# A change to a kernel

A Trainium2 kernel in raw Bass. Each change is traced through the code before it is run; then its result is given, and at the end why.

## The inputs

From the reference program:

~~~python
D_MODEL = 1024
BATCH = 1
SEQ = 512
DEPTH = 1
HEAD_DIM = 64
N_ATTN_HEADS = 8
N_HGRN_HEADS = 8
ATTN_WIDTH = N_ATTN_HEADS * HEAD_DIM
HGRN_WIDTH = N_HGRN_HEADS * HEAD_DIM
MIX_WIDTH = ATTN_WIDTH + HGRN_WIDTH
IN_PROJ_WIDTH = 3 * ATTN_WIDTH + 4 * HGRN_WIDTH
DILATED_CONFIGS = ((128, 1), (512, 4), (2048, 16))
ATTN_BLOCK = 128
HGRN_CHUNK = 32
N_GROUPS = 4
EXPERTS_PER_GROUP = 8
N_EXPERTS = N_GROUPS * EXPERTS_PER_GROUP
EXPERT_TOP_K = 2
D_EXPERT = 512
MOE_BLOCK = 128
EPS = 1e-6
DEPTH_2 = 2
GRID_W = 64
CTX_LEN = 256
N_EVEN = (DEPTH_2 + 1) // 2
N_ODD = DEPTH_2 // 2
D_FF = 4 * D_MODEL
N_MOD = 6
F32 = jnp.float32
MLA_HEADS = 8
MLA_NOPE = 64
MLA_ROPE = 32
MLA_V = 64
MLA_QK = MLA_NOPE + MLA_ROPE
MLA_Q_RANK = 3 * D_MODEL // 8
MLA_KV_RANK = D_MODEL // 4
ROPE_THETA = 10000.0
Q_BLOCK = 128
GLA_HEADS = 4
GLA_DK = 64
GLA_DV = 128
GLA_GATE_RANK = 16
GLA_GATE_NORM = 16.0
GLA_CHUNK = 64
GDN_HEADS = 8
GDN_DK = 64
GDN_DV = 128
GDN_CONV = 3
GDN_CHUNK = 64
def setup_inputs(seed=0):
    out = dict(first_inputs(seed))
    for name, value in second_inputs(seed + 1).items():
        if name != "x":
            out[name + "_2"] = value
    return out
def setup_inputs(seed=0):
    import zlib
    import numpy as np
    out = dict(_drawn_inputs(seed))
    spreads = {}
    factors = {'b_group': 4.838,
     'b_router': 4.939,
     'norm1_w_2': 2.678,
     'mla_q_norm_2': 8.0,
     'mla_w_uq_2': 3.189,
     'mla_kv_norm_2': 8.0,
     'gla_gate_bias_2': 8.0,
     'gla_o_norm_2': 7.632,
     'gdn_o_norm_2': 27.261,
     'norm2_w_2': 5.972}
    for name, (base, spread) in spreads.items():
        noise = np.random.default_rng([zlib.crc32(name.encode()), seed]).standard_normal(out[name].shape)
        drawn = base * np.exp(spread * noise) if base else spread * noise
        out[name] = jnp.asarray(drawn.astype(out[name].dtype))
    for name, factor in factors.items():
        out[name] = (out[name] * factor).astype(out[name].dtype)
    return out
~~~

## The kernel

This version passes the check below. Parts that the changes do not touch are left out, as marked.

~~~python
from contextlib import ExitStack
import numpy as np
import concourse.bass as bass
from concourse import mybir
class Parts:
    pass
P = 128
D = 1024
KT = D // P
S = 512
CTX = 256
TT = S + CTX
BANK = 512
# ... lines 14 to 19 left out
VEC_ROWS = [("norm1_g", 8), ("attn_norm_g", 4), ("hgrn_gamma", 8), ("hgrn_norm_g", 4), ("norm2_g", 8),
# ... lines 21 to 38 left out
def constants():
# ... lines 40 to 50 left out
    mult = ((dist >= 0) & (dist <= 128)) * 1.0 + ((dist >= 0) & (dist % 4 == 0)) + ((dist >= 0) & (dist % 16 == 0))
# ... lines 52 to 56 left out
    row, col = (t // 64).astype(np.float32), (t % 64).astype(np.float32)
    ang = np.stack([row[None, :] * inv[:, None].astype(np.float32), col[None, :] * inv[:, None].astype(np.float32)])
# ... lines 59 to 84 left out
def setup(nc, ctx, d):
    E = Parts()
    E.nc, E.d = nc, d
    E.ps = ctx.enter_context(nc.psum_tensor("ps", [P, 8 * BANK], FP))
    E.bank = lambda b, w=BANK, p=P: E.ps[0:p, b * BANK:b * BANK + w]
    E.hT = ctx.enter_context(nc.sbuf_tensor("hT", [P, KT, TT], FP))
    E.aT = ctx.enter_context(nc.sbuf_tensor("aT", [P, KT, TT], FP))
    E.vcol = ctx.enter_context(nc.sbuf_tensor("vcol", [P, 256], FP))
    E.base = ctx.enter_context(nc.sbuf_tensor("base", [P, 3 * P + 32], FP))
    E.ident, E.ones, E.blk64 = (E.base[:, i * P:(i + 1) * P] for i in range(3))
    E.fold = E.base[:, 3 * P:3 * P + 32]
    E.mod = ctx.enter_context(nc.sbuf_tensor("mod", [P, 2, 6 * KT, 2], FP))
    E.nw = ctx.enter_context(nc.sbuf_tensor("norm_weights", [P, 2, 2, KT, 2], FP))
    E.v = lambda name, i: E.vcol[:, VEC_AT[name] + i:VEC_AT[name] + i + 1]
    def sem(name):
        return nc.alloc_semaphore(name=name)
    E.sem = sem
    E.cst = lambda name: d["cst"][:, CST_AT[name][0]:CST_AT[name][0] + CST_AT[name][1]]
# ... lines 103 to 105 left out
        pe.matmul(E.bank(bank, P), E.ones, E.ident, start=True, stop=True)
# ... lines 107 to 179 left out
def ring_of(E, c, name, ws, slots=2, at_once=True, room=None, early=0):
# ... lines 181 to 186 left out
    def fetch(sp):
        for j, w in enumerate(ws[0:slots]):
            at = early if j == 0 else 0
            if at:
                sp.dma_start(G.tile(j, w)[:, :, 0:at], w[:, :, 0:at]).then_inc(G.early, 16)
            sp.dma_start(G.tile(j, w)[:, :, at:], w[:, :, at:]).then_inc(G.loaded[j], 16)
# ... lines 193 to 201 left out
        self.E, self.T = E, T
# ... lines 203 to 253 left out
        self.E, self.T, self.scale, self.shift = E, T, scale, shift
# ... lines 255 to 261 left out
        E, rstd = self.E, Squares.sum_of(self.E, self.T)
# ... lines 263 to 273 left out
        E, rstd, ns = self.E, Squares.sum_of(self.E, self.T), len(self.segs)
# ... lines 275 to 299 left out
        E = self.E
# ... lines 301 to 309 left out
class NormedTwice(Normed):
    pause, spare = 32, 0
    def __init__(self, E, c, name, scale, shift, roots):
# ... lines 313 to 318 left out
        at = lambda k: E.aT[:, k, 0:S]
        self.sums_out, self.log, self.inverse, self.mean, self.root2 = at(5), at(6), at(4), at(3), at(2)
        self.both, self.ctx_root = at(7), E.aT[:, 7, S:TT]
    def sums(self, pe):
        E = self.E
        pe.wait_ge(self.copied, 1)
        for row, bank in ((0, 4), (64, 5)):
# ... lines 326 to 328 left out
        E = self.E
        act.activation(self.sums_out, E.bank(6), ACT.Copy).then_inc(self.copied, 1)
        act.activation(self.ctx_root, E.bank(7, CTX), ACT.Ln, scale=1.0 / D, bias=EPS).then_inc(self.ctx_rooted, 1)
# ... lines 332 to 334 left out
        act.activation(self.log, E.bank(4), ACT.Ln, scale=1.0 / D, bias=EPS).then_inc(self.logged, 1)
# ... lines 336 to 347 left out
        E = self.E
# ... lines 349 to 351 left out
        E = self.E
# ... lines 353 to 367 left out
        E = self.E
# ... lines 369 to 386 left out
        E = self.E
# ... lines 388 to 396 left out
def gemm(E, name, jobs, banks=8, split=None, ahead=None, normed=None, squares=None, then_fetch=None, then=None, stream=None):
    nc, sem = E.nc, E.sem
    full = sem(f"{name}_bank_full")
    ends, at = [], 0
    for job in jobs:
        at += len(job["units"])
        ends.append(at)
# ... lines 404 to 418 left out
    with ExitStack() as c:
# ... lines 420 to 424 left out
        elif split:
# ... lines 426 to 445 left out
        def _(sp):
# ... lines 447 to 451 left out
            for j, job in enumerate(jobs):
# ... lines 453 to 458 left out
                if "second" in job:
                    sp.dma_start(tile(j)[:, :, 0:job["w"].shape[2]], job["w"]).then_inc(loaded[j % slots], 16)
                    at, more = job["second"]
                    sp.dma_start(tile(j)[:, :, at:at + more.shape[2]], more).then_inc(loaded[j % slots], 16)
# ... lines 463 to 467 left out
        def _(pe):
# ... lines 469 to 472 left out
            elif split:
# ... lines 474 to 489 left out
            for u, (j, (mms, _, _, part)) in enumerate(units):
# ... lines 491 to 504 left out
                elif panel_of[u] is None:
# ... lines 506 to 508 left out
                else:
                    first = panel < 0
# ... lines 511 to 513 left out
                    for k in range(kt):
                        if first:
# ... lines 516 to 520 left out
            if squares:
                for first in range(squares.T // CTX // 2 + squares.T // CTX % 2):
                    who, n = freed_at[len(units) - banks + first]
# ... lines 524 to 548 left out
        def evacuate(eng, me):
            if normed:
# ... lines 551 to 562 left out
                elif twice:
# ... lines 564 to 567 left out
            elif split:
# ... lines 569 to 605 left out
def feature_unit(E, x, n0, m, t0, t1, who, ev, kt=KT):
# ... lines 607 to 609 left out
def token_unit(E, x, t0, n, who, ev, kt=KT, pick=None):
# ... lines 611 to 622 left out
def norm(E, name, src, dst, kt, width, T, scale, shift=None, segs=None):
# ... lines 624 to 627 left out
    with nc.sbuf_tensor(f"{name}_sq", [P, 2, T], FP) as sq, nc.sbuf_tensor(f"{name}_rstd", [P, T], FP) as rstd, \
# ... lines 629 to 658 left out
def gated_norm(E, name, o, dst, tiles, T, width, summer, scale, gate, gate_T=None):
# ... lines 660 to 663 left out
    with nc.sbuf_tensor(f"{name}_sq", [P, 2, T], FP) as sq, nc.sbuf_tensor(f"{name}_rstd", [P, tiles, T], FP) as rstd, \
# ... lines 665 to 699 left out
class Modulation:
    GROUPS = 2 * N_MOD * D // 512
    BATCH = GROUPS // 2
    def __init__(self, E, c, first, ring):
        nc, sem = E.nc, E.sem
        self.E = E
# ... lines 706 to 708 left out
        self.slot = lambda g: (first if g < FIRST else ring)[:, g % 2].rearrange("p (k n) -> p k n", k=KT)
# ... lines 710 to 713 left out
    def fetches(self, first, last):
        return [g for g in range(2, FIRST) if first <= self.UNITS[g - 2] < last]
# ... lines 716 to 728 left out
    def multiply(self, pe, g):
# ... lines 730 to 735 left out
        for k in range(KT):
            at = 32 * (k % 4)
            last = pe.matmul(self.E.ps[at:at + 32, 7 * BANK:8 * BANK], self.cs[:, k, 30 - 2 * n:62 - 2 * n], self.slot(g)[:, k, :],
                             start=(n == 0 and k < 4), stop=(n == self.BATCH - 1 and k >= 4), tile_position=(0, at), skip_group_check=True)
# ... lines 740 to 749 left out
        E, b0 = self.E, VEC_AT["ada_b_2"] + 48 * layer
# ... lines 751 to 760 left out
def attention_and_hgrn(E, room, project):
    nc, d, sem = E.nc, E.d, E.sem
    hT, aT = E.hT, E.aT
    with ExitStack() as c:
# ... lines 765 to 767 left out
        H = Parts()
        H.q, later = sb("h_q", [P, 4, S]), sb("h_rest", [P, 2, KT * S])
        H.f, H.i, H.gate, H.key = (later[:, i // 2, 4 * S * (i % 2):4 * S * (i % 2 + 1)].rearrange("p (n t) -> p n t", n=4) for i in range(4))
# ... lines 771 to 798 left out
        def forget(n):
            def run(act, ps):
                if n == 0:
                    act.wait_ge(stream.full, FIRST)
                act.activation(H.key[:, n, :], ps, ACT.Sigmoid, scale=-1.0)
                return act.activation(H.f[:, n, :], ps, ACT.Sigmoid)
            return run
        gemm(E, "proj1", [group(0, "f", qT, lambda n: act_copy(qT[:, n, :], scale=-0.125)), group(1, "f", kT, None), by_features(2),
                          followed(group(3, "f", H.q, silu(H.q)), turns(2, V)), by_features(5),
                          followed(group(4, "f", H.f, forget), turns(4, H.i)), group(6, "f", H.gate, silu(H.gate))], banks=7, ahead=ring, normed=normed,
# ... lines 809 to 811 left out
        H.dec, H.attn = sb("hg_dec", [P, 4, S // 32]), sb("dil_o", [P, 4, S])
        H.k_in = lambda j, t: aT[:, 2 * j + t // 2, S + P * (t % 2):S + P * (t % 2) + P]
        H.k_in_tile = lambda j: aT[:, 2 * j:2 * j + 2, S:TT]
        H.k_end = aT[:, 4:8, 0:S]
        dilated(E, qT, kT, V, H, stream)
        hgrn(E, qkv, H, stream, project)
def resid_gemm(E, name, w, x, T, gate, squares=None, then_fetch=None, then=None, ahead=None):
# ... lines 819 to 826 left out
    gemm(E, name, [dict(w=kn(w[:, g * 512:(g + 1) * 512]),
                        units=[feature_unit(E, x, n * P, P, a, b, "dve", ev(4 * g + n, s, a, b))
                               for n in range(4) for s, (a, b) in enumerate(segs)]) for g in range(2)],
         split=(x, KT, T), squares=squares, then_fetch=then_fetch, then=then, ahead=ahead)
def dilated(E, qT, kT, V, H, stream):
# ... lines 832 to 840 left out
    with ExitStack() as c:
# ... lines 842 to 850 left out
        with nc.Block() as block:
# ... lines 852 to 862 left out
            def _(pool):
# ... lines 864 to 867 left out
                def low(j):
                    pool.tensor_tensor(H.key[:, j, :], H.key[:, j, :], omlb[:, j:j + 1].to_broadcast([P, S]), ALU.mult).then_inc(key_low, 1)
                def end_keys(j):
                    pool.wait_ge(key_low, j + 1)
                    pool.wait_ge(key_end, j + 1)
                    pool.tensor_tensor(H.k_end[:, j, :], H.k_end[:, j, :], H.key[:, j, :], ALU.mult).then_inc(products, 1)
                def in_keys(j):
                    pool.wait_ge(key_in, j + 1)
                    pool.tensor_tensor(H.k_in_tile(j), H.k_in_tile(j), H.key[:, j, :].rearrange("p (a t) -> p a t", a=2), ALU.mult).then_inc(products, 1)
                def queries(j):
                    pool.wait_ge(b_exp, j + 1)
                    pool.tensor_tensor(H.q[:, j, :], H.q[:, j, :], H.f[:, j, :], ALU.mult).then_inc(products, 1)
# ... lines 880 to 933 left out
            def _(act):
# ... lines 935 to 937 left out
                for t in range(n + 3):
# ... lines 939 to 949 left out
                    if t >= 3 and units[t - 3][1] == 3:
                        j = units[t - 3][0]
                        act.wait_ge(summed, t - 2)
                        act.activation(H.attn[:, j, :], E.bank(6), ACT.Copy).then_inc(taken, 1)
                    if t < n:
                        j = t // 4
                        if t % 4 == 0:
                            act.wait_ge(gated, j + 1)
                            act.activation(H.f[:, j, :], H.f[:, j, :], ACT.Ln).then_inc(logged, 1)
                        if t % 4 == 2:
                            act.wait_ge(rest, j + 1)
                            act.activation(H.k_end[:, j, :], H.k_end[:, j, :], ACT.Exp).then_inc(key_end, 1)
                            act.activation(H.dec[:, j, :], H.dec[:, j, :], ACT.Exp).then_inc(dec_exp, 1)
                            act.activation(H.k_in_tile(j), H.f[:, j, :].rearrange("p (a t) -> p a t", a=2), ACT.Exp, scale=-1.0).then_inc(key_in, 1)
                            act.wait_ge(key_in, j + 1)
                            act.activation(H.f[:, j, :], H.f[:, j, :], ACT.Exp).then_inc(b_exp, 1)
# ... lines 966 to 968 left out
            def _(dve):
# ... lines 970 to 978 left out
                for t in range(n + 2):
# ... lines 980 to 986 left out
                            dve.wait_ge(turned, t - 2)
                        for h2 in range(2):
                            dve.tensor_tensor_reduce(sc[:, t % 3, h2, 0:L], bias[:, 2 * j + h2, off:512], E.bank(2 * (t % 2) + h2, L), 1.0, 3e38,
                                                     ALU.add, ALU.min, neg[:, t, h2:h2 + 1]).then_inc(biased, 1)
                    if t >= 2:
                        u = t - 2
                        dve.wait_ge(turned, u + 1)
                        if u >= 2:
                            dve.wait_ge(summed, u - 1)
                        dve.tensor_copy(pT[:, u % 2, 1, 0:L_of(u)], E.bank(5, L_of(u))).then_inc(turn_dve, 1)
                    if t < n:
                        dve.wait_ge(exped, 2 * t + 2)
                        dve.reciprocal(inv[:, t, :], tot[:, t, :]).then_inc(inverted, 1)
                        j = t // 4
                        if t % 4 == 0:
                            dve.tensor_scalar(H.f[:, j, :], H.f[:, j, :], omlb[:, j:j + 1], lb[:, j:j + 1], ALU.mult, ALU.add).then_inc(gated, 1)
                        if t % 4 == 1:
                            if j == 0:
                                dve.wait_ge(reset_in, 16)
                            dve.wait_ge(logged, j + 1)
                            dve.tensor_tensor_scan(H.f[:, j, :], reset[:], H.f[:, j, :], 0.0, ALU.mult, ALU.add).then_inc(cum, 1)
                            dve.wait_ge(cum, j + 1)
                            b = H.f[:, j, :].rearrange("p (c t) -> p c t", t=C)
                            dve.tensor_copy(H.dec[:, j, :], b[:, :, C - 1]).then_inc(ends, 1)
                            dve.wait_ge(ends, j + 1)
                            dve.tensor_tensor(H.k_end[:, j, :].rearrange("p (c t) -> p c t", t=C), H.dec[:, j, :].unsqueeze(2).to_broadcast([P, NC, C]),
                                              b, ALU.subtract).then_inc(rest, 1)
                    if t - 2 == last_of_batch:
                        stream.finish(dve, 0)
def hgrn(E, qkv, H, stream, project):
    nc, d, sem = E.nc, E.d, E.sem
    C, NC = 32, S // 32
    aT = E.aT
    flat = qkv[:].rearrange("p a t -> p (a t)")
    Sall = flat[:, 0:4 * 64 * NC].rearrange("p (j c v) -> p j c v", j=4, v=64)
    oT = qkv[:, 8:12]
    keys = H.key
    with ExitStack() as c:
        sb = lambda nm, s: c.enter_context(nc.sbuf_tensor(nm, s, FP))
        mask, AT = sb("hg_mask", [P, P]), sb("hg_AT", [P, 2, 2, S])
        sq, rstd, asq, arstd = sb("hg_sq", [P, 2, S]), sb("hg_rstd", [P, 2, S]), sb("dil_sq", [P, 4, S]), sb("dil_rstd", [P, S])
        (cst_in, asquared, asummed, arooted, turned, keys_out, gains, state_steps, states, scored, masked, out, taken, squared,
         summed, rooted, scaled) = (sem(f"hg_{x}") for x in (
             "cst", "asquared", "asummed", "arooted", "turned", "keys_out", "gains", "state_steps", "states", "scored", "masked",
             "out", "taken", "squared", "summed", "rooted", "scaled"))
        bank_k = lambda j: (4, 5, 6, 4)[j]
        bank_o = lambda j: (4, 2)[j % 2]
        with nc.Block() as block:
            @block.sync
            def _(sp):
                sp.dma_start(mask[:], E.cst("hg_mask")).then_inc(cst_in, 16)
                for g in range(EARLY + 2, stream.GROUPS):
                    stream.fetch(sp, g)
                for g in range(2):
                    sp.wait_ge(stream.full, stream.GROUPS - 1 + g)
                    sp.dma_start(project.tile(g, kn(d["w_out"][0][:, 512 * g:512 * g + 512])), kn(d["w_out"][0][:, 512 * g:512 * g + 512]))\
                        .then_inc(project.loaded[g], 16)
            @block.tensor
            def _(pe):
                group = [EARLY]
                def modulate():
                    stream.multiply(pe, group[0])
                    group[0] += 1
                def turn_keys(j):
                    if j == 3:
                        pe.wait_ge(keys_out, 1)
                    for t in range(4):
                        last = pe.transpose(E.bank(bank_k(j))[:, t * P:(t + 1) * P], H.k_end[:, j, t * P:(t + 1) * P], E.ident)
                    last.then_inc(turned, 1)
                def attention_sums():
                    for k in range(4):
                        pe.wait_ge(asquared, k + 1)
                        last = pe.matmul(E.bank(0), E.ones, asq[:, k, :], start=(k == 0), stop=(k == 3))
                    last.then_inc(asummed, 1)
                def gain(j):
# ... lines 1062 to 1073 stand in the diff
                def scores(j):
                    if j == 0:
                        pe.wait_ge(keys_out, 3)
                    else:
                        pe.wait_ge(masked, 2 * j)
                    for t in range(4):
                        for h2 in range(2):
                            lo = 64 * h2
                            last = pe.matmul(E.bank(5 + h2)[:, t * P:(t + 1) * P], H.k_in(j, t)[lo:lo + 64], H.q[lo:lo + 64, j, t * P:(t + 1) * P],
                                             start=True, stop=True)
                    last.then_inc(scored, 1)
                def outputs(j):
                    o = lambda h2: E.ps[64 * h2:64 * h2 + 64, bank_o(j) * BANK:(bank_o(j) + 1) * BANK]
                    pe.wait_ge(masked, 2 * (j + 1))
                    if j == 0:
                        pe.wait_ge(keys_out, 4)
                    elif j == 1:
                        pe.wait_ge(states, 4)
                    else:
                        pe.wait_ge(taken, j - 1)
                    for t in range(4):
                        for h2 in range(2):
                            col = (2 * j + h2) * 64
                            pe.matmul(o(h2)[:, t * P:(t + 1) * P], H.i[:, t, col:col + 64], AT[:, j % 2, h2, t * P:(t + 1) * P],
                                      start=(t == 0), stop=False, skip_group_check=True)
                    pe.wait_ge(states, j + 1)
                    for ch in range(1, NC):
                        for h2 in range(2):
                            lo = 64 * h2
                            last = pe.matmul(o(h2)[:, C * ch:C * ch + C], Sall[lo:lo + 64, j, ch - 1, :],
                                             H.q[lo:lo + 64, j, C * ch:C * ch + C], start=False, stop=(ch == NC - 1), skip_group_check=True)
                    last.then_inc(out, 1)
                def sums(j):
                    pe.wait_ge(squared, j + 1)
                    if j >= 2:
                        pe.wait_ge(rooted, 2 * (j - 2) + 1)
                    else:
                        pe.wait_ge(states, 4)
                    pe.matmul(E.bank(j % 2), E.blk64, sq[:, j % 2, :], start=True, stop=True).then_inc(summed, 1)
                turn_keys(0)
                turn_keys(1)
                turn_keys(2)
                attention_sums()
# ... lines 1117 to 1125 stand in the diff
                modulate()
# ... lines 1127 to 1135 stand in the diff
                modulate()
                sums(1)
                sums(2)
                outputs(3)
                modulate()
                sums(3)
                stream.fold(pe, 1)
                constant_products(E, pe, 5, 8)
            @block.scalar
            def _(act):
                act.preload_act_table_set("natural_log_exp_and_others")
                def copy_keys(j):
                    act.wait_ge(turned, j + 1)
                    act.activation(keys[:, :, j * P:(j + 1) * P], E.bank(bank_k(j)).rearrange("p (t n) -> p t n", t=4), ACT.Copy).then_inc(keys_out, 1)
                def take(j):
                    act.wait_ge(out, j + 1)
                    act.activation(oT[:, j, :], E.bank(bank_o(j)), ACT.Copy).then_inc(taken, 1)
                    act.wait_ge(taken, j + 1)
                    if j >= 2:
                        act.wait_ge(summed, j - 1)
                    act.activation(sq[:, j % 2, :], oT[:, j, :], ACT.Square).then_inc(squared, 1)
                def root(j):
                    act.wait_ge(summed, j + 1)
                    if j >= 2:
                        act.wait_ge(scaled, j - 1)
                    act.activation(rstd[:, j % 2, :], E.bank(j % 2), ACT.Ln, scale=1.0 / 64, bias=EPS).then_inc(rooted, 1)
                    act.wait_ge(rooted, 2 * j + 1)
                    act.activation(rstd[:, j % 2, :], rstd[:, j % 2, :], ACT.Exp, scale=-0.5).then_inc(rooted, 1)
                for k in range(4):
                    act.activation(asq[:, k, :], H.attn[:, k, :], ACT.Square).then_inc(asquared, 1)
                copy_keys(0)
                copy_keys(1)
                copy_keys(2)
                act.wait_ge(asummed, 1)
                act.activation(arstd[:], E.bank(0), ACT.Ln, scale=1.0 / 512, bias=EPS).then_inc(arooted, 1)
                act.wait_ge(arooted, 1)
                act.activation(arstd[:], arstd[:], ACT.Exp, scale=-0.5).then_inc(arooted, 1)
                copy_keys(3)
                take(0)
                take(1)
                root(0)
                take(2)
                root(1)
                root(2)
                take(3)
                stream.copy(act, 1)
                root(3)
# ... lines 1183 to 1189 stand in the diff
                        dve.wait_ge(state_steps, (NC - 2) * j + ch)
                        ins = dve.scalar_tensor_tensor(out=Sall[:, j, ch, :], in0=Sall[:, j, ch - 1, :], scalar=H.dec[:, j, ch:ch + 1],
                                                       in1=gained(ch), op0=ALU.mult, op1=ALU.add)
                        ins.then_inc(state_steps if ch < NC - 2 else states, 1)
                def masks(j):
                    dve.wait_ge(scored, j + 1)
                    if j >= 2:
                        dve.wait_ge(out, j - 1)
                    for h2 in range(2):
                        dve.tensor_tensor(AT[:, j % 2, h2, :].rearrange("p (t n) -> p t n", n=P), mask[:].unsqueeze(1).to_broadcast([P, 4, P]),
                                          E.bank(5 + h2).rearrange("p (t n) -> p t n", n=P), ALU.mult).then_inc(masked, 1)
                def scale(j):
                    dve.wait_ge(rooted, 2 * j + 2)
                    dve.scalar_tensor_tensor(out=aT[:, 4 + j, 0:S], in0=oT[:, j, :], scalar=E.v("hgrn_norm_g", j), in1=rstd[:, j % 2, :],
                                             op0=ALU.mult, op1=ALU.mult).then_inc(scaled, 1)
# ... lines 1205 to 1213 stand in the diff
                state(3)
# ... lines 1215 to 1220 stand in the diff
                stream.finish(dve, 1)
            @block.gpsimd
            def _(pool):
                for j in range(4):
                    pool.wait_ge(scaled, j + 1)
                    pool.tensor_tensor(aT[:, 4 + j, 0:S], aT[:, 4 + j, 0:S], H.gate[:, j, :], ALU.mult)
N_EXP, N_GRP, D_EXP = 32, 4, 512
SLOTS = 64
PAIRS = N_EXP // 2
DUO = 2
DUOS = PAIRS // DUO
def fetch_route(E, R, sp):
    d, of_group = E.d, slice(0, 4)
    sp.dma_start(R.wr[:, :, of_group], kn(d["w_group"][0])).then_inc(R.route_in, 16)
    sp.dma_start(R.wr[:, :, 4:36], kn(d["w_router"][0])).then_inc(R.route_in, 16)
    sp.dma_start(R.bias[of_group, :], d["b_group"].rearrange("o n -> n o")).then_inc(R.route_in, 16)
    sp.dma_start(R.bias[4:36, :], d["b_router"].rearrange("o n -> n o")).then_inc(R.route_in, 16)
    sp.dma_start(R.iota[:], E.cst("iota")[:, 0:8]).then_inc(R.route_in, 16)
    sp.dma_start(R.before[:], E.cst("before")).then_inc(R.route_in, 16)
    sp.dma_start(R.slot[:], E.cst("iota64")).then_inc(R.route_in, 16)
    for s in range(2):
        sp.dma_start(R.slot_of[SLOTS * s:SLOTS * (s + 1), :], E.cst("iota64")[0:1, :].rearrange("o n -> n o")).then_inc(R.route_in, 16)
def route(E, R):
    nc, d, sem = E.nc, E.d, E.sem
    with ExitStack() as c:
        sb = lambda n, s, dt=FP: c.enter_context(nc.sbuf_tensor(n, s, dt))
        LT, eye, of_all = sb("r_LT", [36, S]), sb("r_eye", [P, P], mybir.dt.float32r), sb("r_of_all", [P, 32])
        L, grp, m8, g8, iota = sb("r_L", [P, 4, 36]), sb("r_grp", [P, 4, 8]), sb("r_m8", [P, 4, 8]), sb("r_g8", [P, 4, 8]), R.iota
        idx, idf = sb("r_idx", [P, 4, 8], mybir.dt.uint32), sb("r_idf", [P, 4, 8])
        m8b, idxb, idfb = sb("r_m8b", [P, 4, 8]), sb("r_idxb", [P, 4, 8], mybir.dt.uint32), sb("r_idfb", [P, 4, 8])
        ex, ohg, sel, tmp = sb("r_ex", [P, 4, 4]), sb("r_ohg", [P, 4, 4]), sb("r_sel", [P, 4, 8]), sb("r_tmp", [P, 4, 8])
        s1, s2, s3, s4 = (sb(f"r_s{i}", [P, 4, 1]) for i in range(4))
        Gt, mem = R.gate, sb("r_mem", [P, 4, 32])
        mem8, fullest, need = sb("r_mem8", [P, 4, 8]), sb("r_fullest", [P, 1]), sb("r_need", [P, 8])
        summed, rooted, scaled, logits, biased, by_token, v, a, ranked, counted, turned, rest, high, low, eye_out = (
            sem(f"route_{x}") for x in ("summed", "rooted", "scaled", "logits", "biased", "by_token", "dve", "act", "ranked", "counted",
                                        "turned", "rest", "high", "low", "eye_out"))
        rstd = Squares.sum_of(E, S)
        units = [(t, half) for half in range(2) for t in range(4)]
        bank_of = lambda u: (2, 3, 4, 5, 7)[u % 5]
        piece = lambda half: slice(half * P // 2, (half + 1) * P // 2)
        with nc.Block() as block:
            @block.sync
            def _(sp):
                sp.dma_start(pieces(R.wd), pair(d["w_down"], 0)).then_inc(R.in_d, 16)
            @block.tensor
            def _(pe):
                Squares.end_sums(E, pe, S).then_inc(summed, 1)
                pe.wait_ge(R.route_in, 144)
                def row(u):
                    t, half = units[u]
                    if u >= 5:
                        pe.wait_ge(low, u - 4)
                    for i in range(4):
                        last = pe.matmul(E.bank(bank_of(u))[:, i * P:(i + 1) * P], E.aT[:, 4 * half + i, t * P:(t + 1) * P], E.ident,
                                         start=(i == 0), stop=False, skip_group_check=True)
                    last.then_inc(turned, 1)
                def less_high(u):
                    t, half = units[u]
                    pe.wait_ge(high, u + 1)
                    pe.matmul(E.bank(bank_of(u)).rearrange("p (f k) -> p f k", k=KT), eye[:], by_pieces(R.xh[:, t, :], KT)[:, piece(half), :],
                              start=False, stop=True, skip_group_check=True).then_inc(rest, 1)
                for k in range(KT):
                    pe.wait_ge(scaled, k + 1)
                    last = pe.matmul(E.bank(0, S, 36), R.wr[:, k, :], E.aT[:, k, 0:S], start=(k == 0), stop=(k == KT - 1))
                    if 4 <= k < 7:
                        row(k - 4)
                last.then_inc(logits, 1)
                row(3)
                pe.wait_ge(eye_out, 1)
                less_high(0)
                pe.wait_ge(biased, 1)
                for t in range(4):
                    last = pe.transpose(E.bank(1)[:, 36 * t:36 * t + 36], LT[:, t * P:(t + 1) * P], E.ident[0:36, 0:36])
                last.then_inc(by_token, 1)
# ... lines 1296 to 1687 left out
        R.wr, R.bias, R.iota, R.before, R.slot = sb("r_w", [P, KT, 36]), sb("r_bias", [36, 1]), sb("r_iota", [P, 8]), sb("r_before", [P, P]), \
# ... lines 1689 to 1754 left out
def output_and_mlp(E, c, layer, T, w, ring, ahead, fetch, follow=None):
# ... lines 1756 to 1800 left out
        bank = lambda st, n, s, w: E.bank(4 * (st % 2) + 2 * n + s, w)
# ... lines 1802 to 1917 left out
    aT = E.aT
# ... lines 1919 to 1971 left out
def mla_units(E, qh, kh, V, project):
# ... lines 1973 to 1977 left out
    with ExitStack() as c:
# ... lines 1979 to 1983 left out
        with nc.Block() as block:
# ... lines 1985 to 1988 left out
            def _(pe):
                def scores(u):
                    j, i, h2, k0 = units[u]
                    if u >= 2:
                        pe.wait_ge(exped, u - 1)
                    for a in range(0, TT - k0, BANK):
                        b = min(a + BANK, TT - k0)
                        last = pe.matmul(score(u, b)[:, a:b], qh[0:QK, 2 * j + h2, i * P:(i + 1) * P], kh[0:QK, 2 * j + h2, k0 + a:k0 + b],
                                         start=True, stop=True)
                    last.then_inc(scored, 1)
# ... lines 1999 to 2006 left out
                def outputs(w):
                    j, i, _, k0 = units[2 * w]
                    pe.wait_ge(evac_a, 2 * w + 2)
                    pe.wait_ge(evac_v, 2 * w + 2)
                    if i in (0, 4) and j >= 1:
                        pe.wait_ge(ctx_out if i else latent_out, j)
                    K = (TT - k0) // P
                    for k in range(K):
                        for h2 in range(2):
                            h = 2 * j + h2
                            last = pe.matmul(E.ps[64 * h2:64 * h2 + 64, 6 * BANK + i * P:6 * BANK + (i + 1) * P],
                                             V[:, k0 // P + k, h * 64:(h + 1) * 64], pT[:, w % 2, h2, k * P:(k + 1) * P],
                                             start=(k == 0), stop=(k == K - 1), skip_group_check=True)
                    last.then_inc(summed, 1)
                for t in range(n + 5):
                    if t < n:
                        scores(t)
                    if 3 <= t <= n + 2:
                        turns(t - 3)
                    if t >= 5 and t % 2:
                        outputs((t - 5) // 2)
# ... lines 2028 to 2091 left out
def gla_and_queries(E, X, cq, ckv, kpe, gq, gk, gv, gg, glow, qh, V, gate_dram):
# ... lines 2093 to 2101 left out
    with ExitStack() as c:
# ... lines 2103 to 2116 left out
        (reset_in, w_in, stored, squared, summed, rooted, scaled, logit, biased, negated, exped, logged, sigmoid, cum, ends, expo, key_exp, dec_exp,
         in_exp, key_mul, in_mul, key_turned, key_act, key_dve, half_gains, gains, state_steps, states, unit, unit_act, unit_dve,
         scored, masked, out, taken, rest, uq_in, rotated, trig_in, swapped, with_sin, with_cos, roped) = (sem(f"gla_{n}") for n in (
             "reset_in", "w_in", "gates_stored", "squared", "summed", "rooted", "scaled", "logit", "biased", "negated", "exped", "logged", "sigmoid", "cum", "ends",
             "expo", "key_exp", "dec_exp", "in_exp", "key_mul", "in_mul", "key_turned", "key_act", "key_dve", "half_gains", "gains",
             "state_steps", "states", "unit", "unit_act", "unit_dve", "scored", "masked", "out", "taken", "rest",
# ... lines 2123 to 2136 left out
        with nc.Block() as block:
# ... lines 2138 to 2152 left out
            def _(pe):
# ... lines 2154 to 2162 left out
                def sums(x, first, count, parts):
                    for k in range(count):
                        pe.wait_ge(squared, first + k + 1)
                        for bank, a, b in parts:
                            last = pe.matmul(E.bank(bank, b - a), E.ones, sq(first + k)[:, a:b], start=(k == 0), stop=(k == count - 1))
# ... lines 2168 to 2197 left out
                def gain(i):
                    z, j = pair_of(i)
                    q = ORDER[i]
                    pe.wait_ge(key_act, i + 1)
                    pe.wait_ge(key_dve, i + 1)
                    if i == 0:
                        pe.wait_ge(biased, 2)
                        pe.wait_ge(rooted, 4)
                    else:
                        pe.wait_ge(states, i)
                    def part(r, t, at):
                        for h2 in range(2):
                            last = pe.matmul(E.ps[64 * h2:64 * h2 + 64, at:at + P], keys[64 * r:64 * r + 64, t, q * P + 64 * h2:q * P + 64 * h2 + 64],
                                             gv[64 * r:64 * r + 64, t, (2 * j + h2) * P:(2 * j + h2 + 1) * P], start=True, stop=True)
                        return last
                    for t in (4, 5):
                        last = part(0, t, 7 * BANK + P * place(z, t))
                    last.then_inc(half_gains, 1)
                    for t in range(4):
                        for r in range(2):
                            part(r, t, (5 + r) * BANK + P * place(z, t))
                    pe.wait_ge(half_gains, i + 1)
                    for t in (4, 5):
                        last = part(1, t, 7 * BANK + 256 + P * place(z, t))
                    last.then_inc(gains, 1)
                def scores(u):
                    j, g = pairs[u]
                    pe.wait_ge(in_mul, 4 * (j + 1))
                    if u >= 2:
                        pe.wait_ge(masked, 2 * (u - 1))
                    elif u == 1:
                        pe.wait_ge(unit_act, acts_upto(len(fill) - 1))
                        pe.wait_ge(unit_dve, dves_upto(len(fill) - 1))
                    for i in range(2):
                        t = 2 * g + i
                        for z in range(2):
                            for h2 in range(2):
                                lo, at = 64 * h2, (2 * i + z) * P
                                last = pe.matmul(E.bank(bank_s(u, h2))[:, at:at + P], ki[lo:lo + 64, 2 * z + j, t * P:(t + 1) * P],
                                                 qd[lo:lo + 64, 2 * z + j, t * P:(t + 1) * P], start=True, stop=True)
                    last.then_inc(scored, 1)
                def outputs(u):
                    j, g = pairs[u]
                    o = lambda h2: E.bank(bank_o(u, h2), 2 * P)
                    pe.wait_ge(masked, 2 * (u + 1))
                    pe.wait_ge(states, 2 * j + 2)
                    if u >= 2:
                        pe.wait_ge(taken, 2 * (u - 1))
                    else:
                        pe.wait_ge(states, 4)
                    for i in range(2):
                        for h2 in range(2):
                            h = 2 * j + h2
                            for z in range(2):
                                pe.matmul(o(h2)[:, i * P:(i + 1) * P], gv[:, 2 * g + i, h * P:(h + 1) * P], AT[:, u % 2, h2, i, z, :],
                                          start=(i == 0 and z == 0), stop=False, skip_group_check=True)
                    left = [(z, ch) for z in range(2) for ch in range(4) if step_of(z, 4 * g + ch)]
                    for z, cc in left:
                        ch = 4 * g + cc
                        for h2 in range(2):
                            lo = 64 * h2
                            last = pe.matmul(o(h2)[:, 64 * cc:64 * cc + 64], St[lo:lo + 64, 2 * z + j, step_of(z, ch) - 1, :],
                                             qd[lo:lo + 64, 2 * z + j, ch * 64:(ch + 1) * 64],
                                             start=False, stop=((z, cc) == left[-1]), skip_group_check=True)
                    last.then_inc(out, 1)
# ... lines 2263 to 2267 left out
                for i in range(4):
# ... lines 2269 to 2271 left out
                    gain(i)
# ... lines 2273 to 2275 left out
                scores(0)
                for u in range(n):
                    if u + 1 < n:
                        scores(u + 1)
# ... lines 2280 to 2284 left out
                    outputs(u)
# ... lines 2286 to 2345 left out
            def _(dve):
# ... lines 2347 to 2368 left out
                def scale(x, first, count, r, gain):
                    dve.wait_ge(rooted, 2 * r + 2)
                    for k in range(count):
                        dve.scalar_tensor_tensor(out=x[:, k, :], in0=x[:, k, :], scalar=E.v(gain, k), in1=rstd(r), op0=ALU.mult,
# ... lines 2373 to 2378 left out
                def gained(i, step):
                    z, odd, p = pair_of(i)[0], step % 2, (step % 4 if step < 4 else step - 4) // 2
                    r = odd if z == 0 else 1 - odd
                    at = (7 * BANK + 256 * r if step < 4 else (5 + r) * BANK) + P * p
                    return E.ps[:, at:at + P]
                def state(i):
# ... lines 2385 to 2387 left out
                    dve.tensor_copy(St[:, q, 0, :], gained(i, 0)).then_inc(state_steps, 1)
                    for step in range(1, NCH - 1):
                        dve.wait_ge(state_steps, (NCH - 2) * i + step)
                        ch = chunk_of(z, step)
                        ins = dve.scalar_tensor_tensor(out=St[:, q, step, :], in0=St[:, q, step - 1, :], scalar=dec[:, q, ch:ch + 1],
                                                       in1=gained(i, step), op0=ALU.mult, op1=ALU.add)
                        ins.then_inc(state_steps, 1) if step < NCH - 2 else ins.then_inc(states, 1)
# ... lines 2395 to 2430 left out
                for u in range(n):
# ... lines 2432 to 2440 left out
                    elif u < n - 1:
# ... lines 2442 to 2448 left out
            def _(pool):
                pool.wait_ge(uq_in, 48)
                part_of = lambda at: heads[:, :, at:at + 32].rearrange("p m (a f) -> p m a f", a=2)
# ... lines 2452 to 2592 left out
        G.S = own[:, NCH * 256:NCH * 256 + 2048].rearrange("p (i n) -> p i n", i=2)
# ... lines 2594 to 2602 left out
        self.E, self.U, self.eye, self.loaded = E, U, eye, E.sem("delta_cst")
        self.lev = E.hT[:, 0:LEVELS, S:S + P]
    def fetch(self, sp):
        E = self.E
# ... lines 2607 to 2611 left out
class ChunkGates:
    def __init__(self, E, G, gate, ab, gate_dram, room):
        self.E, self.G, self.gate, self.ab, self.gate_dram = E, G, gate, ab, gate_dram
        self.U, self.x, self.e = (room[:, at:at + n].rearrange("p (s n) -> p s n", s=k) for at, n, k in ((0, 256, 2), (256, 96, NCH), (352, 96, NCH)))
# ... lines 2616 to 2620 left out
        bank = lambda at, n: E.bank(7)[:, at:at + n]
# ... lines 2622 to 2624 left out
        E, d = self.E, self.E.d
# ... lines 2626 to 2650 left out
        E, G = self.E, self.G
# ... lines 2652 to 2711 left out
def short_conv(E, w, q, k, vc, xh, xl, ring, own, gates, constants):
# ... lines 2713 to 2716 left out
    sq, rstd = ([own[:, at + TT * i:at + TT * i + TT] for i in range(2)] for at in (3072, 3072 + 2 * TT))
    squared, summed, rooted, used, turned, keys_out = (sem(f"l2_{x}") for x in ("squared", "summed", "rooted", "used", "turned", "keys_out"))
    loaded, ring = ring.loaded, ring.ring[:].rearrange("p s (k n) -> p s k n", k=KT)
    with ExitStack() as c:
# ... lines 2721 to 2727 left out
        with nc.Block() as block:
# ... lines 2729 to 2773 left out
            def _(act):
# ... lines 2775 to 2794 left out
                for n in range(tiles + 1):
# ... lines 2796 to 2815 left out
                    if n >= 1:
# ... lines 2817 to 2821 left out
                        elif m < 8:
# ... lines 2823 to 2886 left out
def delta(E, G, O, room, more, gate_dram, project, constants):
    nc, d, sem = E.nc, E.d, E.sem
    with ExitStack() as c:
# ... lines 2890 to 2896 left out
        for p in range(2):
            b = {}
            for i, n in enumerate(names):
                at = 6 * p + i
                spare = 512 * (4 * p + i - 6)
                b[n] = room[:, 512 * at:512 * at + 512] if i < 6 else more[:, spare:spare + 512] if i < 10 else sb(f"gdn{p}_{n}", [P, 512])[:]
# ... lines 2903 to 2916 left out
        piece = lambda u, r, b, at, half: E.ps[64 * half:64 * half + 64, (2 * (u % 2) + b) * BANK + 256 * r + 64 * at:
                                               (2 * (u % 2) + b) * BANK + 256 * r + 64 * at + 64]
        pieces = lambda u, r, b, at: E.ps[:, (2 * (u % 2) + b) * BANK + 256 * r + 64 * at:(2 * (u % 2) + b) * BANK + 256 * r + 64 * at + 64]
        state = lambda b, at, half, kind: E.ps[64 * half:64 * half + 64, (4 + 2 * kind + b) * BANK + P * at:(4 + 2 * kind + b) * BANK + P * at + P]
        rows = lambda t, half: t[64 * half:64 * half + 64]
        both = lambda t: t.rearrange("p (b n) -> p b n", b=2)
# ... lines 2923 to 2933 left out
        def after(eng, s_, u, i=1, per=1):
# ... lines 2935 to 2940 left out
        def norm_by(eng, s, c_):
            at = 8 * (s - 8) + 4 * c_
            o = O[:, complete(s)[c_]].rearrange("p a n -> p (a n)").rearrange("p (i n) -> p i n", n=P)
            return eng.tensor_tensor(o, o, ss[:, at:at + 4].unsqueeze(2).to_broadcast([P, 4, P]), ALU.mult)
        with nc.Block() as block:
# ... lines 2946 to 2953 left out
            def _(pe):
# ... lines 2955 to 2996 left out
                def first(u):
# ... lines 2998 to 3064 left out
                def gain(s):
                    pe.wait_ge(vna, s + 1)
                    pe.wait_ge(vnv, s + 1)
                    after(pe, ke, s)
                    if lat(s - 1):
                        pe.wait_ge(oadd, 2 * step_lat(s - 1))
                    for z in range(2):
                        for j in range(2):
                            for g in range(2):
                                for a in range(2):
                                    last = mm(state(g, 2 * z + j, a, 1), rows(zja(buffers(s)["ke"]), g)[:, z, j, a], rows(azj(vn[:]), g)[:, a, z, j])
                    last.then_inc(ds, 1)
# ... lines 3077 to 3091 left out
                def outputs(s):
                    pe.wait_ge(os_, step_lat(s))
                    pe.wait_ge(qk[s % 2], (s - 4) // 2 + 1)
                    for a in range(2):
                        for z in range(2):
                            for j in range(2):
                                for g in range(2):
                                    last = mm(state(a, 2 * z + j, g, 1), rows(zaj(buffers(s)["qk"]), g)[:, z, a, j], rows(azj(vn[:]), g)[:, a, z, j],
                                              start=False, stop=(z == 1 and j == 1))
                    last.then_inc(oo, 1)
                for n in range(STEPS + 2):
# ... lines 3103 to 3123 left out
                    if s is not None and s + 1 < STEPS:
                        gain(s)
                    if new is not None:
                        first(new)
# ... lines 3128 to 3143 left out
                    if s is not None and lat(s):
                        outputs(s)
# ... lines 3146 to 3157 left out
                for late in range(2):
                    for u, (i, h) in enumerate(out_units):
                        for ch in range(4 * h, 4 * h + 4):
# ... lines 3161 to 3164 left out
                            elif u == 0:
                                pe.wait_ge(normed_p, 6)
                            elif u == 6:
# ... lines 3168 to 3175 left out
            def _(act):
# ... lines 3177 to 3194 left out
                def half(s):
# ... lines 3196 to 3198 left out
                    elif s:
# ... lines 3200 to 3211 left out
                def norm_of(s):
# ... lines 3213 to 3215 left out
                    for c_, ch in enumerate(complete(s)):
                        for i in range(4):
                            at = 8 * (s - 8) + 4 * c_ + i
                            last = act.activation(squares[:, 4 * c_ + i, :], O[:, ch, i // 2, P * (i % 2):P * (i % 2) + P], ACT.Square,
                                                  accum_out=ss[:, at:at + 1])
# ... lines 3221 to 3261 left out
            def _(dve):
# ... lines 3263 to 3267 left out
                    dve.tensor_tensor(blocks(b["E"]).rearrange("p (z i) n -> p z i n", z=2), region(u, 1).rearrange("p z (i n) -> p z i n", n=64),
                                      G.GC[:, u, :].rearrange("p (z i) -> p z i", z=2).unsqueeze(3).to_broadcast([P, 2, 4, 64]),
                                      ALU.subtract).then_inc(t1[u % 2], 1)
# ... lines 3271 to 3288 left out
                def scores(u):
                    b = buffers(u)
                    after_lat(dve, kq, u)
                    after(dve, wt, u)
                    after_lat(dve, em, u)
                    if lat(u - 2):
                        dve.wait_ge(oo, step_lat(u - 2))
                    dve.tensor_tensor(b["qk"].rearrange("p (z a n) -> p z a n", z=2, a=2), b["EM"].rearrange("p (z a n) -> p z a n", z=2, a=2),
                                      region(u, 1).rearrange("p a (z n) -> p z a n", z=2), ALU.mult).then_inc(qk[u % 2], 1)
# ... lines 3298 to 3314 left out
                def half(s):
# ... lines 3316 to 3318 left out
                    elif s:
# ... lines 3320 to 3342 left out
                for n in range(STEPS + 2):
# ... lines 3344 to 3375 left out
                    if old is not None and lat(old):
                        scores(old)
# ... lines 3378 to 3452 left out
        E = setup(nc, ctx, d)
# ... lines 3454 to 3524 left out
~~~

## The check

Each version is built for the chip and then run in the instruction-level simulator with its race detector on. The run must end, and the outputs must be finite and agree with the reference within bounds. A version can fail by a data race, a semaphore race, a deadlock, NaN or inf, wrong values, a read of memory that it has not written, or a refusal by the build. The simulator fills memory that was never written with NaN and refuses most reads of bytes that still belong to an earlier tile. The race detector takes semaphore waits and drains, with what follows from them, as order. Queue order serves between TensorE's matmuls and transposes, except in the row-tile case below; on another engine it does not order a compute instruction's write after an earlier compute instruction's read, whatever the distance. It also counts as data races, when nothing orders them, two engines on one PSUM bank and 32-partition quadrant, reads included; two matmuls from different row tiles of one tiling mode into one bank and quadrant; and two Pool instructions in which different Q7 cores both read or both write the same 16 partitions, the cores being counted from each operand's start partition. A wait on an engine's compute instruction covers its earlier compute instructions. Most reads of SBUF or PSUM bytes last written under another tensor's name are refused, padding included.

## Change 1, to the kernel above

~~~diff
--- before.py
+++ after.py
@@ -1062,12 +1062,12 @@
                     pe.wait_ge(keys_out, j + 1)
                     if j == 0:
                         pe.wait_ge(arooted, 1)
-                    else:
-                        pe.wait_ge(states, j)
+                    elif j >= 2:
+                        pe.wait_ge(states, j - 1)
                     for ch in range(NC):
                         t, r = ch // 4, ch % 4
                         for h2 in range(2):
-                            col, at = (2 * j + h2) * 64, r * BANK + 64 * t
+                            col, at = (2 * j + h2) * 64, r * BANK + 256 * (j % 2) + 64 * t
                             last = pe.matmul(E.ps[64 * h2:64 * h2 + 64, at:at + 64], keys[32 * r:32 * r + 32, t, col:col + 64],
                                              H.i[32 * r:32 * r + 32, t, col:col + 64], start=True, stop=True)
                     last.then_inc(gains, 1)
@@ -1117,9 +1117,9 @@
                 modulate()
                 gain(0)
                 turn_keys(3)
+                gain(1)
                 scores(0)
                 modulate()
-                gain(1)
                 modulate()
                 gain(2)
                 scores(1)
@@ -1127,9 +1127,9 @@
                 outputs(0)
                 gain(3)
                 modulate()
-                outputs(1)
                 scores(2)
                 modulate()
+                outputs(1)
                 sums(0)
                 outputs(2)
                 scores(3)
@@ -1183,7 +1183,9 @@
             @block.vector
             def _(dve):
                 def state(j):
-                    gained = lambda ch: E.ps[:, ch % 4 * BANK + 64 * (ch // 4):ch % 4 * BANK + 64 * (ch // 4) + 64]
+                    def gained(ch):
+                        at = ch % 4 * BANK + 256 * (j % 2) + 64 * (ch // 4)
+                        return E.ps[:, at:at + 64]
                     dve.wait_ge(gains, j + 1)
                     dve.tensor_copy(Sall[:, j, 0, :], gained(0)).then_inc(state_steps, 1)
                     for ch in range(1, NC - 1):
@@ -1205,9 +1207,6 @@
                 dve.wait_ge(cst_in, 16)
                 state(0)
                 masks(0)
-                dve.wait_ge(arooted, 2)
-                for k in range(4):
-                    dve.scalar_tensor_tensor(out=aT[:, k, 0:S], in0=H.attn[:, k, :], scalar=E.v("attn_norm_g", k), in1=arstd[:], op0=ALU.mult, op1=ALU.mult)
                 state(1)
                 state(2)
                 masks(1)
@@ -1215,6 +1214,9 @@
                 masks(2)
                 scale(0)
                 masks(3)
+                dve.wait_ge(arooted, 2)
+                for k in range(4):
+                    dve.scalar_tensor_tensor(out=aT[:, k, 0:S], in0=H.attn[:, k, :], scalar=E.v("attn_norm_g", k), in1=arstd[:], op0=ALU.mult, op1=ALU.mult)
                 scale(1)
                 scale(2)
                 scale(3)
~~~

### Trace

1. The hunks in order.
 - `gain`: the wait `states >= j` for j ≥ 1 becomes `states >= j - 1` for j ≥ 2; the output column gains `256 * (j % 2)`, in banks 0-3.
 - PE order: `gain(1)` moves ahead of `scores(0)` and two `modulate()` calls.
 - PE order: `outputs(1)` moves behind `scores(2)` and a `modulate()`.
 - `state`: the read address `gained` gains the same `256 * (j % 2)`.
 - DVE: the wait `arooted >= 2` and the four `attn_norm_g` products into `aT[:, 0:4, 0:S]` leave the place after `masks(0)`.
 - DVE: they return after `masks(3)`.

2. Addresses. `NC` is 16, so `t = ch // 4` runs 0..3 and `r = ch % 4` picks the bank. For ch=0, j=1: `at = 0 + 256 + 0`, columns 256-319 of bank 0. For ch=6: r=2, t=1, `at = 1024 + 256 + 64 = 1344`, bank 2. For ch=15: `at = 3*512 + 256 + 192 = 1984`, ending at 2047, the last column of bank 3. `gained(ch)` computes the same number, so writer and reader agree. Even j uses columns 0-255, odd j 256-511. No bytes of j and j+1 overlap.

3. Accumulation bits: does `gain(1)` with `start=True` damage `gain(0)`? Each product is a single `start=True, stop=True` matmul. The Trainium skill's page on PSUM says first_mm clears bits, not data, so the stored gains(0) values stay.

4. Is the pair `gain(1)` on PE and `state(0)` on DVE still ordered?
 - `gain(1)` waits on `keys_out >= 2` and, with j=1, on neither branch (`if j == 0`, `elif j >= 2`).
 - Before it on PE stand `gain(0)`, with `last.then_inc(gains, 1)`, and `turn_keys(3)`, with `keys_out >= 1`. Those waits concern ACT copies only.
 - `state(0)` on DVE starts at `gains >= 1`, met when `gain(0)` ends, and reads `E.ps[:, at:at + 64]` on all 128 partitions of banks 0, 1, 2, 3 through ch=14. Its completion signals are `state_steps` and `states`; PE waits on neither before `gain(1)`.
 - `gain(1)` writes partitions 0-63 and 64-127 of banks 0-3, columns 256-511.
 So the `tensor_copy` of ch=0 reads bank 0, all quadrants, while `gain(1)`'s ch=0, 4, 8, 12 matmuls write bank 0. Nothing orders them in either direction: state(0) waits for gain(0), not for gain(1).

5. Do disjoint columns excuse that? The PSUM page says the guard is bank × quadrant, not address, and that a different address in the same bank and quadrant still collides. The check counts two engines on one bank and quadrant as a data race. The columns split the bytes, not the bank, so the pair in step 4 is a fault.

6. Later trips. `gain(2)` waits `states >= 1`, which covers state(0) but not `state(1)`, reading banks 0-3 once `gains >= 2`. `gain(3)` waits `states >= 2`, leaving `state(2)` open after `gains >= 3`. Same fault twice more.

7. Does the reordering deadlock? PE: `scores(2)` needs `masked >= 4`, given by `masks(1)`, which needs `scored >= 2` from `scores(1)`, earlier on PE. `outputs(1)` needs `states >= 4` and `masked >= 4`; `state(3)` needs `gains >= 4`, earlier. `masks(2)` needs `out >= 1` and `scored >= 3`, both reachable. `scale(0)` needs `rooted >= 2`; `root(0)` follows `take(1)`, which needs `outputs(1)`, and `sums(0)` next. `scores(3)` needs `masked >= 6`, ahead of `scale(0)` on DVE. `masks(3)` then gets `scored >= 4`. No cycle.

8. The moved attention product: `arstd` is finished at `arooted` 2, `H.attn` is not rewritten here, and the Pool block touches only `aT[:, 4 + j]`. `scale(j)` writes tiles 4-7, so tiles 0-3 meet no new partner. `outputs(1)` in bank 2 still waits for `states >= 4`. These close.

9. Weighing: no hang and no changed values follow from the order, but PE writes and DVE reads of banks 0-3 stand unordered on any schedule, first between `gain(1)` and `state(0)`. The race detector is forecast to report a PSUM bank conflict.

Verdict before the run: it fails with a data race (chance of passing: 3 in 100).

### Result

The version failed with a data race.

~~~text
PsumBankConflict: PSUM bank conflict (core 0): DVE READ(ps) and the earlier PE WRITE(ps) both use PSUM bank 0, partitions 0-31, and nothing orders them: the earlier instruction is PE instruction #1163 and engine DVE is only synchronized with PE instructions through #1158.
Prior Instruction I-2309 :  PE Matmult wait:S[hg_keys_out]>=2 out=[dt.float32@ps_set+256:[[4096, 64], [1, 64]]] in=[dt.float32@h_rest_set+2176:[[8192, 32], [1, 64]], dt.float32@h_rest_set+6272:[[8192, 32], [1, 64]]] start_tensor_calc=True stop_tensor_calc=True tile_size=(32, 64) tile_position=(0, 0) 
Current Instruction I-2758 : DVE TensorCopy wait:S[hg_gains]>=1 out=[dt.float32@a_qkv_set:[[6144, 128], [1, 64]]] in=[dt.float32@ps_set:[[4096, 128], [1, 64]]]  update:S[hg_state_steps]++1
~~~

## Why change 1 failed

Another version passed the same check. Against the failing version (the hunks that bear on the fault; one other is left out):

~~~diff
--- before.py
+++ after.py
@@ -1062,12 +1062,12 @@
                     pe.wait_ge(keys_out, j + 1)
                     if j == 0:
                         pe.wait_ge(arooted, 1)
-                    elif j >= 2:
-                        pe.wait_ge(states, j - 1)
+                    else:
+                        pe.wait_ge(states, j)
                     for ch in range(NC):
                         t, r = ch // 4, ch % 4
                         for h2 in range(2):
-                            col, at = (2 * j + h2) * 64, r * BANK + 256 * (j % 2) + 64 * t
+                            col, at = (2 * j + h2) * 64, r * BANK + 64 * t
                             last = pe.matmul(E.ps[64 * h2:64 * h2 + 64, at:at + 64], keys[32 * r:32 * r + 32, t, col:col + 64],
                                              H.i[32 * r:32 * r + 32, t, col:col + 64], start=True, stop=True)
                     last.then_inc(gains, 1)
@@ -1117,19 +1117,19 @@
                 modulate()
                 gain(0)
                 turn_keys(3)
-                gain(1)
                 scores(0)
                 modulate()
+                gain(1)
                 modulate()
                 gain(2)
                 scores(1)
                 modulate()
+                gain(3)
                 outputs(0)
-                gain(3)
                 modulate()
                 scores(2)
+                outputs(1)
                 modulate()
-                outputs(1)
                 sums(0)
                 outputs(2)
                 scores(3)
@@ -1183,9 +1183,7 @@
             @block.vector
             def _(dve):
                 def state(j):
-                    def gained(ch):
-                        at = ch % 4 * BANK + 256 * (j % 2) + 64 * (ch // 4)
-                        return E.ps[:, at:at + 64]
+                    gained = lambda ch: E.ps[:, ch % 4 * BANK + 64 * (ch // 4):ch % 4 * BANK + 64 * (ch // 4) + 64]
                     dve.wait_ge(gains, j + 1)
                     dve.tensor_copy(Sall[:, j, 0, :], gained(0)).then_inc(state_steps, 1)
                     for ch in range(1, NC - 1):
~~~

The changed `gain` gives odd `j` (each `j` is a pair of heads) their own columns, `256 * (j % 2)`, and in exchange relaxes the wait on `states`. With j=1 neither branch runs, and `gain(1)` now stands right behind `gain(0)` and `turn_keys(3)`. Its matmuls still write banks 0-3. Meanwhile `state(0)`, released by `gains >= 1`, reads those banks.

The message shows exactly this. The PE Matmult waits `hg_keys_out>=2` and writes 64 partitions at `ps_set+256`, in bank 0; the conflict is reported on partitions 0-31. The DVE TensorCopy waits `hg_gains>=1` and reads `ps_set` from column 0. DVE is synchronized with PE only through #1158, and the matmul is #1163.

The deciding rule is on the Trainium skill's page "PSUM — Partial Sum Buffer": two engines are kept apart by bank and 32-partition quadrant, not by address. Disjoint columns therefore do not help.

The repair restores `pe.wait_ge(states, j)`, so each gain after the first waits until the previous `state` has read its banks, and returns `gain(1)` behind `scores(0)`. The wait is the cure; with the columns restored every `j` uses the same bytes again, and the same wait makes that reuse safe. A chip would be exposed too: that page reports `PSUM_COLLISION` with wrong read data when such accesses overlap. Not run on a chip here.

The trace in hindsight. The forecast was right. Steps 4 and 5 decided it: `gain(1)` against `state(0)`, same bank and quadrant, unordered; the message names that pair. Step 9 holds for the missing order, and the message confirms the first pair. Step 1 miscounts: `gain(1)` moves ahead of `scores(0)` and one `modulate()`, not two, since the second `modulate()` already stood behind it; the verdict does not rest on this. Step 6's later pairs, `gain(2)` with `state(1)` and `gain(3)` with `state(2)`, were not run; the passing version lacks them, since `pe.wait_ge(states, j)` is back. Steps 7 and 8, on deadlock and the moved products, are not settled by this run, which stopped earlier; the passing version orders PE differently again, and one of its hunks is not printed.

To carry over. When a change double-buffers a PSUM region by columns and relaxes the wait guarding its reuse, check whether both halves share a bank and quadrant with the other engine's reader.
